# A change to a kernel

A Trainium2 kernel in raw Bass. Each change is traced through the code before it is run; then its result is given, and at the end why.

## The inputs

From the reference program:

~~~python
D_MODEL = 1024
BATCH = 1
SEQ = 256
DEPTH = 2
CHUNK = 64
Q_BLOCK = 128
CONV_WIDTH = 1024
CONV_GROUPS = 16
CONV_K = 3
MLA_HEADS = 16
QK_NOPE = 64
QK_ROPE = 32
V_DIM = 64
Q_LORA = 256
KV_LORA = 128
ROPE_THETA = 10000.0
N_BRANCH = 2
D_FF_DENSE = 2816
N_EXPERTS = 8
TOP_K = 2
D_FF_EXPERT = 1792
N_DENSE = (DEPTH + 1) // 2
N_MOE = DEPTH // 2
EPS = 1e-6
IN_SIZES = (CONV_WIDTH, CONV_WIDTH, CONV_WIDTH, Q_LORA, KV_LORA + QK_ROPE, N_BRANCH * D_MODEL)
IN_COLS = sum(IN_SIZES)
kernel_name = "hybrid_shortconv_mla_moe_trunk"
_drawn_inputs = setup_inputs
def setup_inputs(seed: int = 0) -> dict:
    key = jax.random.key(seed)
    ks = jax.random.split(key, 32)
    def nrm(k, shape, fan_in):
        return jax.random.normal(k, shape, jnp.float32) * (fan_in ** -0.5)
    def gain(k, shape):
        return 1.0 + 0.05 * jax.random.normal(k, shape, jnp.float32)
    x = jax.random.normal(ks[0], (BATCH, SEQ, D_MODEL), jnp.float32)
    offset = jax.random.randint(ks[1], (BATCH,), 0, 64, dtype=jnp.int32) * CHUNK
    positions = offset[:, None] + jnp.arange(SEQ, dtype=jnp.int32)[None, :]
    H = MLA_HEADS
    return {
        "x": x,
        "positions": positions,
        "norm_mix": gain(ks[2], (DEPTH, D_MODEL)),
        "w_in": nrm(ks[3], (DEPTH, D_MODEL, IN_COLS), D_MODEL),
        "b_gate": 0.02 * jax.random.normal(ks[4], (DEPTH, N_BRANCH * D_MODEL), jnp.float32),
        "conv_w": nrm(ks[5], (DEPTH, CONV_K, 1, CONV_WIDTH), CONV_K),
        "w_conv_out": nrm(ks[6], (DEPTH, CONV_WIDTH, D_MODEL), CONV_WIDTH),
        "norm_q": gain(ks[7], (DEPTH, Q_LORA)),
        "norm_kv": gain(ks[8], (DEPTH, KV_LORA)),
        "w_uq": nrm(ks[9], (DEPTH, Q_LORA, H * (QK_NOPE + QK_ROPE)), Q_LORA),
        "w_ukv": nrm(ks[10], (DEPTH, KV_LORA, H * (QK_NOPE + V_DIM)), KV_LORA),
        "w_attn_out": nrm(ks[11], (DEPTH, H * V_DIM, D_MODEL), H * V_DIM),
        "w_mix_out": nrm(ks[12], (DEPTH, D_MODEL, D_MODEL), D_MODEL),
        "norm_ffn": gain(ks[13], (DEPTH, D_MODEL)),
        "dense_w_gate": nrm(ks[14], (N_DENSE, D_MODEL, D_FF_DENSE), D_MODEL),
        "dense_w_up": nrm(ks[15], (N_DENSE, D_MODEL, D_FF_DENSE), D_MODEL),
        "dense_w_down": nrm(ks[16], (N_DENSE, D_FF_DENSE, D_MODEL), D_FF_DENSE),
        "router_w": nrm(ks[17], (N_MOE, D_MODEL, N_EXPERTS), D_MODEL),
        "moe_w_gate": nrm(ks[18], (N_MOE, N_EXPERTS, D_MODEL, D_FF_EXPERT), D_MODEL),
        "moe_w_up": nrm(ks[19], (N_MOE, N_EXPERTS, D_MODEL, D_FF_EXPERT), D_MODEL),
        "moe_w_down": nrm(ks[20], (N_MOE, N_EXPERTS, D_FF_EXPERT, D_MODEL), D_FF_EXPERT),
        "norm_final": gain(ks[21], (D_MODEL,)),
    }
def setup_inputs(seed=0):
    import zlib
    import numpy as np
    out = dict(_drawn_inputs(seed))
    spreads = {}
    factors = {'norm_q': 2.828, 'norm_kv': 3.466}
    for name, (base, spread) in spreads.items():
        noise = np.random.default_rng([zlib.crc32(name.encode()), seed]).standard_normal(out[name].shape)
        drawn = base * np.exp(spread * noise) if base else spread * noise
        out[name] = __import__('jax').numpy.asarray(drawn.astype(out[name].dtype))
    for name, factor in factors.items():
        out[name] = (out[name] * factor).astype(out[name].dtype)
    return out
~~~

## The kernel

This version passes the check below. Parts that the changes do not touch are left out, as marked.

~~~python
from contextlib import ExitStack
import concourse.bass as bass
import numpy as np
from concourse import mybir
F32 = mybir.dt.float32
F32R = mybir.dt.float32r
I32 = mybir.dt.int32
U32 = mybir.dt.uint32
ACT = mybir.ActivationFunctionType
ALU = mybir.AluOpType
AX = mybir.AxisListType.X
ds = bass.ds
# ... lines 13 to 15 left out
S = 256
# ... lines 17 to 20 left out
HEADS, NOPE, ROPE, VD = 16, 64, 32, 64
# ... lines 22 to 31 left out
NB = 512
HB = 256
HC = HB // P
SLOT = 2048
G_CHUNKS = ((0, 3), (3, 3), (6, 2))
COL_B, COL_C, COL_U, COL_LAT, COL_G = 0, D, 2 * D, 3 * D, 3 * D + LAT
BLK_LAT, BLK_CU, BLK_B, BLK_GATE0, BLK_UQ, BLK_UKV, BLK_CONV, BLK_GATE, BLK_CONV1, BLK_ATT, BLK_MIX, MIXER = (
    0, 1, 5, 7, 8, 9, 10, 11, 14, 15, 17, 19)
DENSE = F_DENSE // HB
MIX = (0, MIXER + DENSE)
FFN = (MIXER, 2 * MIXER + DENSE)
SLAB_SIZES = tuple(n * NB for _, n in G_CHUNKS)
# ... lines 44 to 49 left out
def weight_slot(block, j):
    if isinstance(block, int) and (block >= MIX[1] or (block, j) == (MIX[1] - 1, 2)):
        return (j + 1) % 3
    return j
def free_after(block, j):
    return {(MIX[1] - 1, 2): (0, MIX[1]), (MIX[1], 0): (1, MIX[1]), (MIX[1], 1): (2, MIX[1] - 1)}.get((block, j), (j, block))
def raw_value(block, j, first):
    if j == 2:
        return 16 * (block + 1)
    doubled = {MIX[0]: 0, FFN[0]: 0, MIX[1]: DENSE, FFN[1]: DENSE}[first]
    return 16 * (first + doubled) + (32 if first in FFN else 16) * (block - first + 1)
GRANULE_AHEAD = {6 * g + s: (BLK_GATE + g + 1, j) for g in range(2) for s, j in ((2, 0), (4, 1), (6, 2))}
GRANULE_AHEAD.update({14: (BLK_CONV1, 0), HEADS + 2: (BLK_CONV1, 1)})
PAIR_CU, PAIR_B, PAIR_GATE0, PAIR_UQ, PAIR_UKV, PAIR_CONV, PAIR_GATE, PAIR_CONV1, PAIR_ATT, PAIR_MIX, PAIRS = (
# ... lines 64 to 122 left out
def build_trunk(nc, x, positions, norm_mix, w_in, b_gate, conv_w, w_conv_out, norm_q, norm_kv, w_uq, w_ukv,
# ... lines 124 to 126 left out
    with ctx:
# ... lines 128 to 141 left out
        def sem(name):
            return ctx.enter_context(nc.semaphore(name))
        raw, _, h_hi, h_lo = regions(
            [("raw", [P, 2, 3, SLOT])],
            [("raw_pad", [P, H_SLOTS[0], SLOT_W]), ("h_hi", [P, NT, D], F32R), ("h_lo", [P, NT, D], F32R)])
        w_hi = place("w_hi", [P, 3, SLOT], F32R)
        w_lo = place("w_lo", [P, 3, SLOT], F32R)
# ... lines 149 to 152 left out
        ident = place("ident", [P, P])
# ... lines 154 to 165 left out
        small = place("small", [P, 64])
# ... lines 167 to 206 left out
        raw_slot = raw[:, :, :, :].rearrange("p a j (u n) -> p (a j u) n", n=SLOT_W)
        acc = proj[:, 1, :, :].rearrange("p t (c s) -> p (t c) s", s=S)
        hT = mixed[:, :, :].rearrange("p t (c s) -> p (t c) s", s=S)
        bT_hi, bT_lo, w_hi_more, w_lo_more = regions(
            [("bT_hi", [P, KC, S], F32R), ("bT_lo", [P, KC, S], F32R)],
            [("w_hi_more", [P, 2, SLOT_W], F32R), ("w_lo_more", [P, 2, SLOT_W], F32R)])
        qkT, s_buf = mixed[:, 0, NB:2 * NB], mixed[:, 1, NB:NB + 3 * P]
        hi_slot, lo_slot = (
            [(b[:, :, :].rearrange("p j (u n) -> p (j u) n", n=SLOT_W), n) for n in (2, 3, 4, 5, 0, 1)] + [(more, 0), (more, 1)]
            for b, more in ((w_hi, w_hi_more), (w_lo, w_lo_more)))
# ... lines 217 to 225 left out
        raw_in = [sem(f"raw_in{j}") for j in range(3)]
        hi_made = [sem(f"hi_made{j}") for j in range(3)]
        lo_made = [sem(f"lo_made{j}") for j in range(3)]
        used = [sem(f"used{j}") for j in range(3)]
        h_in = [sem(f"h_in{u}") for u in range(2)]
        rows_in, gain_in, bias_in, router_in, pos_in = (sem(n) for n in (
            "rows_in", "gain_in", "bias_in", "router_in", "pos_in"))
        ident_made, consts_made, cols_tr, cols_made = (sem(n) for n in ("ident_made", "consts_made", "cols_tr", "cols_made"))
        row0_in, gain0_tr, gain0_made, first_hi, first_lo = (sem(n) for n in (
            "row0_in", "gain0_tr", "gain0_made", "first_hi", "first_lo"))
        first_in = [sem(f"first_in{c}") for c in range(KC)]
        first_tr, first_aT_hi, first_aT_lo = (sem(n) for n in ("first_tr", "first_aT_hi", "first_aT_lo"))
        sq_act, sq_dve, rstd_made = (sem(n) for n in ("sq_act", "sq_dve", "rstd_made"))
        tr_made, tr_hi, tr_lo = (sem(n) for n in ("tr_made", "tr_hi", "tr_lo"))
        out_made, act_out, dve_out = sem("out_made"), [sem("act_out0"), sem("act_out1")], [sem("dve_out0"), sem("dve_out1")]
        lat_squared, lat_rstd_made, lat_scaled, lat_tr, lat_hi, lat_lo = (sem(n) for n in (
# ... lines 242 to 247 stand in the diff
        gu_made, silu_made, hid_made, hid_tr, hT_hi_made, hT_lo_made, h_new = (sem(n) for n in (
            "gu_made", "silu_made", "hid_made", "hid_tr", "hT_hi_made", "hT_lo_made", "h_new"))
        xn_hi_made, xn_lo_made, chosen_made, ranks_made, iota_made, flag_made, sel_made, x_hi_tr, x_lo_tr, x_hi_in, x_lo_in, selT_tr, selT_in, y_hi_made, y_lo_made, back_made = (
            sem(n) for n in ("xn_hi_made", "xn_lo_made", "chosen_made", "ranks_made", "iota_made", "flag_made", "sel_made", "x_hi_tr", "x_lo_tr",
                             "x_hi_in", "x_lo_in", "selT_tr", "selT_in", "y_hi_made", "y_lo_made", "back_made"))
        e_raw_in = [sem(f"e_raw_in{s}") for s in range(RAW_SLOTS)]
        e_hi_made, e_lo_made, e_used, e_silu_made, e_hid_made, e_hid_tr, e_hT_hi_made, e_hT_lo_made = (sem(n) for n in (
            "e_hi_made", "e_lo_made", "e_used", "e_silu_made", "e_hid_made", "e_hid_tr", "e_hT_hi_made", "e_hT_lo_made"))
        logits_made, lmax_made, lexp_made, rw_scaled, hT_act, hT_dve, ones_made, angle_made, sines_made = (sem(n) for n in (
            "logits_made", "lmax_made", "lexp_made", "rw_scaled", "hT_act", "hT_dve", "ones_made", "angle_made", "sines_made"))
        weighed, squared, var_made, weighted, scaled_act, scaled_dve, h_hi_made, h_lo_made, first_columns, order_made, gates_made, gate_tr, gate_in, e_fold_made, e_folded = (sem(n) for n in (
            "weighed", "squared", "var_made", "weighted", "scaled_act", "scaled_dve", "h_hi_made", "h_lo_made", "first_columns", "order_made", "gates_made", "gate_tr", "gate_in", "e_fold_made", "e_folded"))
        down_made, dve_link, pool_link, stored = (sem(n) for n in ("down_made", "dve_link", "pool_link", "stored"))
# ... lines 261 to 265 left out
        def by_dve(pair, t):
            return pair == PAIR_GATE0 or pair >= PAIR_GATE or (t == 0 and PAIR_UKV <= pair < PAIR_CONV)
        def wait_read(eng, L, pair, t):
            mine = [by_dve(p, t) == by_dve(pair, t) for p in range(PAIRS)]
            eng.wait_ge((dve_out if by_dve(pair, t) else act_out)[t], sum(mine) * L + sum(mine[:pair + 1]))
# ... lines 271 to 292 left out
        def wait_out(eng, L, pair, t):
            if pair == PAIR_UKV and t == 1:
                pair, t = pair + 1, 0
            if t == 0:
                eng.wait_ge(out_made, OUTS * L + 1 + pair + 1)
            else:
                b, j = ((BLK_CU + pair, 2) if pair < PAIR_UQ else (BLK_UQ, pair - PAIR_UQ) if pair < PAIR_UKV else
                        (BLK_UKV, pair - PAIR_UKV - 1) if pair < PAIR_CONV else (BLK_CONV + pair - PAIR_CONV, 2))
                eng.wait_ge(used[j], MIX[L] + b + 1)
        def wait_pair_free(eng, L, pair, t):
            if pair >= 2:
                wait_read(eng, L, pair - 2, t)
# ... lines 305 to 354 left out
        def _(sp):
            loaded_reg = sp.alloc_register("loaded")
            def load(b, j, first, parts, settled=False):
# ... lines 358 to 363 left out
                if settled or b >= 2:
                    sp.wait_ge(lo_made[j], b - 1)
                if settled or b >= 1:
                    sp.wait_ge(raw_in[j], loaded)
                for dst, src in parts:
                    sp.dma_start(dst, src).then_inc(raw_in[j], 16)
            def slot(b, j, n, width):
                return raw[:, b % 2, j, 0:n * width].rearrange("p (c n) -> p c n", n=width)
            def slab(b, first, w, col, width=NB):
                for j, (c0, n) in enumerate(G_CHUNKS):
                    load(b, j, first, [(slot(b, j, n, width), w[:, c0:c0 + n, col:col + width])])
# ... lines 375 to 394 left out
            for L in range(DEPTH):
                B = MIX[L]
                w_in_c = chunks(w_in[L])
                if L == 0:
                    for c, j, at_c in FIRST:
                        if c == 2:
                            input_half(1)
                        sp.dma_start(raw[:, 0, j, at_c * LAT:(at_c + 1) * LAT], w_in_c[:, c, COL_LAT:COL_LAT + LAT]).then_inc(
# ... lines 403 to 424 left out
                else:
                    def expert_loads(r):
# ... lines 427 to 429 left out
                        for i in range(PER_ROUND * r, PER_ROUND * (r + 1)):
# ... lines 431 to 439 left out
                            if RAW_BEFORE[i] is None:
                                s = (i + RAW_SLOTS // 2) % RAW_SLOTS
                                sp.wait_ge(lo_made[s % 6 // 2], MIX[1] + (BLK_MIX, BLK_MIX + 1)[s < RAW_SLOTS // 2] + 1)
# ... lines 443 to 523 left out
        def _(act):
            def hi(b, j, n, first, settled=False):
                act.wait_ge(raw_in[j], raw_value(b, j, first))
                if settled or b >= 1:
                    reader, value = free_after(b, j) if isinstance(b, int) else (j, b)
                    act.wait_ge(used[reader], value)
                act.activation(w_hi[:, weight_slot(b, j), 0:n], raw[:, b % 2, j, 0:n], ACT.Copy).then_inc(hi_made[j], 1)
            def his(L, b):
                first = MIX[L] if b < MIXER else FFN[L]
                for j in range(3 if b < MIXER else 2):
                    hi(MIX[L] + b, j, mixer_sizes(b)[j], first)
# ... lines 535 to 537 left out
            def transposed_hi(use, dst, banks=range(4)):
                for n in banks:
                    act.wait_ge(tr_made, 4 * use + n + 1)
                    act.activation(dst[:, 2 * n:2 * n + 2, :], bank[B_T + n][:, :].rearrange("p (c s) -> p c s", s=S),
                                   ACT.Copy).then_inc(tr_hi, 1)
            def residual_hi(N, use, halves, at_bank=(4, 5, 6, 7)):
                for n in (n for u in halves for n in (2 * u, 2 * u + 1)):
                    act.wait_ge(tr_made, 4 * use + n + 1)
                    for x in range(2):
# ... lines 547 to 552 stand in the diff
                    act.activation(dst(t), bank[2 * (pair % 2) + t][:, :], ACT.Copy,
                                   scale=rstd[2 * L][:, t:t + 1] if pair < PAIR_UQ else 1.0).then_inc(act_out[t], 1)
            def mixer(L):
                B = MIX[L]
                if L == 0:
                    act.wait_ge(gain0_made, 1)
                    for n in range(4):
                        for c, j, at_c in FIRST[2 * n:2 * n + 2]:
                            act.wait_ge(tr_made if c % 2 else first_tr, n + 1)
                            act.activation(aT_hi[:, c, :], bank[T_FIRST[c]][:, 0:S], ACT.Copy,
                                           scale=norm_gain_col(0, c)).then_inc(tr_hi if c % 2 else first_aT_hi, 1)
                            act.wait_ge(raw_in[LAST_OF[c]] if c in LAST_OF else first_in[c], 16)
                            act.activation(w_hi[:, j, at_c * LAT:(at_c + 1) * LAT], raw[:, 0, j, at_c * LAT:(at_c + 1) * LAT],
                                           ACT.Copy).then_inc(hi_made[LAST_OF[c]] if c in LAST_OF else first_hi, 1)
                    hi(B + BLK_CU, 0, SLAB_SIZES[0], B)
                    square_tile(0)
                    for j in (1, 2):
                        hi(B + BLK_CU, j, SLAB_SIZES[j], B)
                else:
                    residual_hi(2, 4, (0,), T_MIXER1)
                    hi(B, 2, LAT_SIZES[2], B)
# ... lines 574 to 577 left out
                for t in range(NT):
                    act.wait_ge((out_made, used[2])[t], (OUTS * L + 1, MIX[L] + BLK_LAT + 1)[t])
# ... lines 580 to 582 left out
                for t in range(NT):
                    act.activation(mixed[:, t, LAT - ROPE:LAT], bank[B_LAT + t][:, LAT - ROPE:LAT], ACT.Copy,
                                   scale=rstd[2 * L][:, t:t + 1]).then_inc(lat_scaled, 1)
                if L == 0:
                    hi(B + BLK_CU + 1, 0, SLAB_SIZES[0], B)
                act.wait_ge(lat_rstd_made, 2 * (L + 1))
                for t in range(NT):
                    for n, (a, b) in enumerate(((0, Q_LORA), (Q_LORA, Q_LORA + KV_LORA))):
                        act.activation(mixed[:, t, a:b], bank[B_LAT + t][:, a:b], ACT.Copy,
# ... lines 592 to 595 left out
                for p in range(6):
                    if L == 0 and p == 0:
                        for j in (1, 2):
                            hi(B + BLK_CU + 1, j, SLAB_SIZES[j], B)
                    elif p < 5:
                        his(L, BLK_CU + p + 1)
                    else:
                        for j in range(2):
                            hi(B + BLK_GATE0, j, SLAB_SIZES[j], B)
                    out_copy(L, PAIR_CU + p, lambda t: proj[:, p // 2, t, p % 2 * NB:(p % 2 + 1) * NB])
                    if p == 1:
                        for c in range(LC):
                            act.wait_ge(lat_tr, 2 * L + (1 if c < 2 else 2))
                            act.activation(lT_hi[:, c, :], bank[B_LT + c // 2][:, c % 2 * S:(c % 2 + 1) * S], ACT.Copy,
                                           scale=latent_gain_col(L, c)).then_inc(lat_hi, 1)
                    if p == 4:
                        for n in range(4):
                            act.wait_ge(z_tr, 4 * L + n + 1)
                            act.activation(zT[:, 2 * n:2 * n + 2, :], bank[B_T + n][:, :].rearrange("p (c s) -> p c s", s=S),
                                           ACT.Copy).then_inc(z_in, 1)
                hi(B + BLK_GATE0, 2, SLAB_SIZES[2], B)
                hi(B + BLK_UQ, 0, UQ_SIZES[0], B)
                for n in range(4):
                    act.wait_ge(prod_made, 4 * L + n + 1)
                    act.activation(bT_hi[:, 2 * n:2 * n + 2, :], acc[:, 2 * n:2 * n + 2, :], ACT.Copy).then_inc(prod_hi, 1)
                for j in (1, 2):
                    hi(B + BLK_UQ, j, UQ_SIZES[j], B)
                act.wait_ge(prod_lo, 4 * (L + 1))
                for j in range(3):
                    hi(B + BLK_UKV, j, UKV_SIZES[j], B)
                    out_copy(L, PAIR_UQ + j, lambda t: q[:, t, j * NB:(j + 1) * NB])
                for c in range(4):
                    wait_out(act, L, PAIR_UKV + c, 1)
                    src = bank[2 * ((PAIR_UKV + c) % 2) + 1][:, :].rearrange("p (h d) -> p h d", d=NOPE + VD)
                    act.activation(k[:, 1, :].rearrange("p (h d) -> p h d", d=QK)[:, 4 * c:4 * c + 4, 0:NOPE],
# ... lines 631 to 643 stand in the diff
                        if n:
                            act.wait_ge(s_made, HEADS * L + n)
                        act.activation(qkT[0:QK, :], bank[B_QK][0:QK, :], ACT.Copy).then_inc(qk_in, 1)
                    if 1 <= n <= HEADS:
                        act.wait_ge(max_made, 2 * (HEADS * L + n))
                        if n >= 2:
                            act.wait_ge(p_tr, HEADS * L + n - 1)
                            act.wait_ge(inv_made, HEADS * L + n - 1)
                        act.activation(p_buf[:, 0:P], s_buf[:, 0:P], ACT.Exp, bias=neg_max[:, 0:1],
                                       accum_out=row_sum[:, 0:1]).then_inc(p_made, 1)
                        act.activation(p_buf[:, P:3 * P], s_buf[:, P:3 * P], ACT.Exp, bias=neg_max[:, 1:2],
                                       accum_out=row_sum[:, 1:2]).then_inc(p_made, 1)
                    if 2 <= n <= HEADS + 1:
# ... lines 657 to 659 left out
                        act.activation(pT[:, :], bank[B_PT][:, 0:3 * P], ACT.Copy).then_inc(p_in, 1)
                    if n == HEADS + 2:
                        transposed_hi(4 * L + 1, aT_hi, (0, 1))
                    if n in GRANULE_AHEAD:
                        b, j = GRANULE_AHEAD[n]
                        hi(B + b, j, SLAB_SIZES[j], B)
                hi(B + BLK_CONV1, 2, SLAB_SIZES[2], B)
                transposed_hi(4 * L + 1, aT_hi, (2, 3))
                hi(B + BLK_ATT, 0, SLAB_SIZES[0], B)
                for t in range(NT):
                    wait_read(act, L, GATE_PAIR[3], t)
                    act.activation(gates[:, t, :], gates[:, t, :], ACT.Sigmoid).then_inc(gate_made, 1)
                    hi(B + BLK_ATT, t + 1, SLAB_SIZES[t + 1], B)
                his(L, BLK_ATT + 1)
                hi(B + BLK_MIX, 0, SLAB_SIZES[0], B)
                transposed_hi(4 * L + 2, bT_hi, (0, 1))
                for j in (1, 2):
                    hi(B + BLK_MIX, j, SLAB_SIZES[j], B)
                transposed_hi(4 * L + 2, bT_hi, (2, 3))
                his(L, BLK_MIX + 1)
                if L == 0:
                    hi(B + MIXER, 0, SLOT, FFN[0])
                    residual_hi(1, 3, (0,))
                    hi(B + MIXER, 1, SLOT, FFN[0])
# ... lines 684 to 691 left out
            def residual_copies(banks):
                for n in banks:
                    act.wait_ge(tr_made, 28 + n + 1)
                    act.activation(hT[:, 2 * n:2 * n + 2, :], bank[B_T + n][:, :].rearrange("p (c s) -> p c s", s=S),
                                   ACT.Copy).then_inc(hT_act, 1)
            def expert_hi(first):
                for m in sorted({SPLIT_OF[first], SPLIT_OF[first + 1]}):
# ... lines 699 to 701 left out
                    if W_BEFORE[i] is None:
                        act.wait_ge(used[min(i // 2, 2)], MIX[1] + BLK_MIX + 2)
                    else:
                        act.wait_ge(e_used, W_BEFORE[i + n - 1] + 1)
                    act.activation(split_of(hi_slot, m), raw_of(i, n), ACT.Copy).then_inc(e_hi_made, 1)
            def silu(F, fb):
                for t in range(NT):
                    act.wait_ge((gu_made, used[1])[t], (fb + 1, F + 1)[t])
                    act.activation(sg[:, t, :], bank[B_GU + t][:, 0:HB], ACT.Silu,
                                   scale=rstd[1][:, t:t + 1]).then_inc(silu_made, 1)
            def hidden_hi(fb, dst=hT_hi):
                act.wait_ge(hid_tr, fb + 1)
                act.activation(dst[:, :, :], bank[B_HT][:, :].rearrange("p (c s) -> p c s", s=S), ACT.Copy).then_inc(hT_hi_made, 1)
# ... lines 715 to 746 left out
            for t in range(NT):
                act.wait_ge(weighed, 2 + t + 1)
                act.activation(xn_hi[:, t, :], hg[:, t, :], ACT.Copy, scale=rstd[3][:, t:t + 1]).then_inc(xn_hi_made, 1)
            act.wait_ge(lmax_made, 1)
            for t in range(NT):
                act.activation(rt[:, t, 5, 0:1], rt[:, t, 4, 0:1], ACT.Exp, scale=rstd[3][:, t:t + 1]).then_inc(lexp_made, 1)
# ... lines 753 to 770 left out
            def sel_transposed(r, p, b):
                act.wait_ge(selT_tr, PAIRS_E * r + p + 1)
                act.activation(selT[:, p % 2, :, :], bank[b][:, :].rearrange("p (x s) -> p x s", s=S), ACT.Copy).then_inc(selT_in, 1)
            def slot_gates(r, p, b):
                act.wait_ge(gate_tr, PAIRS_E * r + p + 1)
                act.activation(slot_gate[:, p % 2, :], bank[b][:, 0:2], ACT.Copy).then_inc(gate_in, 1)
            def fold_low(r, k, banks, part):
# ... lines 778 to 781 left out
                for u in range(2):
                    act.activation(fold[:, u * HN:(u + 1) * HN], bank[banks[u]][:, 0:HN], ACT.Copy).then_inc(e_fold_made, 1)
# ... lines 784 to 792 left out
            def hidden_hi_half(r, k, q, b):
                act.wait_ge(e_hid_tr, 2 * (STEPS * r + k) + q + 1)
                if is_small(k):
                    act.activation(hT_small[k % 2][:, :, 0, :], bank[b][:, 0:HK * SMALL].rearrange("p (c s) -> p c s", s=SMALL),
                                   ACT.Copy).then_inc(e_hT_hi_made, 2)
                else:
                    c0, c1 = ((0, 4), (4, HK))[q]
                    act.activation(hT_hi_buf[:, c0 * P:c1 * P], bank[b][:, 0:(c1 - c0) * P], ACT.Copy).then_inc(e_hT_hi_made, 1)
# ... lines 801 to 809 left out
            def residual_high(r):
                act.wait_ge(h_new, 4 + 4 * (PAIRS_E * r + PAIRS_E - 1))
                act.wait_ge(e_lo_made, h_slots_read(r, H_SLOTS[0:2]))
                for t in range(NT):
                    act.activation(h_hi[:, t, :], h[:, t, :], ACT.Copy).then_inc(h_hi_made, 1)
# ... lines 815 to 865 left out
            def end(r):
# ... lines 867 to 872 left out
                for u in range(2):
                    part = weighted_sum[:, 0, u * NB:(u + 1) * NB]
                    act.activation(part, part, ACT.Copy, scale=rstd[4][:, 0:1]).then_inc(scaled_act, 1)
# ... lines 876 to 879 left out
        def _(dve):
            links = [0]
            def link(*ins):
                for i in ins:
                    links[0] += 1
                    i.then_inc(dve_link, 1)
                dve.wait_ge(dve_link, links[0])
            def lo(b, j, n):
                s = weight_slot(b, j)
# ... lines 889 to 894 stand in the diff
            def square_tile(N):
                wait_residual(dve, N)
                dve.tensor_tensor_reduce(out=xs[:, 1, :], in0=h[:, 1, :], in1=h[:, 1, :], scale=1.0, scalar=0.0,
                                         op0=ALU.mult, op1=ALU.add, accum_out=sq_sum[:, 1:2]).then_inc(sq_dve, 1)
            def end(_):
                dve.wait_ge(gain_in, 32)
                for t in range(NT):
                    for u in range(2):
# ... lines 903 to 905 left out
                        part = slice(u * NB, (u + 1) * NB)
# ... lines 907 to 913 left out
            def transposed_lo(use, dst, dst_hi, banks=range(4)):
                for n in banks:
                    dve.wait_ge(tr_hi, 4 * use + n + 1)
                    dve.tensor_tensor(dst[:, 2 * n:2 * n + 2, :], bank[B_T + n][:, :].rearrange("p (c s) -> p c s", s=S),
                                      dst_hi[:, 2 * n:2 * n + 2, :].bitcast(F32), ALU.subtract).then_inc(tr_lo, 1)
            def residual_lo(N, use, halves, at_bank=(4, 5, 6, 7)):
                for n in (n for u in halves for n in (2 * u, 2 * u + 1)):
                    dve.wait_ge(tr_hi, 4 * use + n + 1)
                    for x in range(2):
                        last = dve.scalar_tensor_tensor(out=aT_lo[:, 2 * n + x, :], in0=bank[at_bank[n]][:, x * S:(x + 1) * S],
                                                        scalar=norm_gain_col(N, 2 * n + x),
                                                        in1=aT_hi[:, 2 * n + x, :].bitcast(F32), op0=ALU.mult, op1=ALU.subtract)
# ... lines 926 to 928 left out
            def rotary_table():
# ... lines 930 to 939 left out
                link(dve.tensor_scalar(turns[:, 2], turns[:, 1], magic, None, ALU.subtract))
# ... lines 941 to 953 left out
            def add_down(t, u):
                dve.wait_ge((down_made, used[2])[u], (1, FFN[0] + DENSE)[u])
                part = h[:, t, u * NB:(u + 1) * NB]
                dve.tensor_tensor(part, part, bank[2 * t + u][:, :], ALU.add).then_inc(h_new, 1)
            def mixer(L):
# ... lines 959 to 965 left out
                if L == 0:
# ... lines 967 to 970 left out
                    for n in range(4):
                        for c, j, at_c in FIRST[2 * n:2 * n + 2]:
                            dve.wait_ge(tr_hi if c % 2 else first_aT_hi, n + 1)
                            dve.scalar_tensor_tensor(out=aT_lo[:, c, :], in0=bank[T_FIRST[c]][:, 0:S],
                                                     scalar=norm_gain_col(0, c), in1=aT_hi[:, c, :].bitcast(F32),
                                                     op0=ALU.mult, op1=ALU.subtract).then_inc(tr_lo if c % 2 else first_aT_lo, 1)
                            if c in LAST_OF:
                                dve.wait_ge(hi_made[j], 1)
# ... lines 979 to 982 left out
                            dve.tensor_tensor(w_lo[:, j, part], raw[:, 0, j, part], w_hi[:, j, part].bitcast(F32),
                                              ALU.subtract).then_inc(lo_made[j] if c in LAST_OF else first_lo, 1)
# ... lines 985 to 1007 left out
                for p in range(6):
                    if L == 0 and p == 0:
                        for j in (1, 2):
                            lo(B + BLK_CU + 1, j, SLAB_SIZES[j])
                    elif p < 5:
                        los(L, BLK_CU + p + 1)
                    if p == 1:
                        for c in range(LC):
                            dve.wait_ge(lat_hi, LC * L + (2 if c < 2 else 3))
                            dve.scalar_tensor_tensor(out=lT_lo[:, c, :], in0=bank[B_LT + c // 2][:, c % 2 * S:(c % 2 + 1) * S],
                                                     scalar=latent_gain_col(L, c),
                                                     in1=lT_hi[:, c, :].bitcast(F32), op0=ALU.mult,
                                                     op1=ALU.subtract).then_inc(lat_lo, 1)
# ... lines 1021 to 1024 left out
                    if p == 4:
# ... lines 1026 to 1028 left out
                        for back in (1, 2):
                            link(*[dve.scalar_tensor_tensor(out=acc[:, c, back:], in0=zT[:, c, 0:S - back], scalar=tap[2 - back][c],
                                                            in1=acc[:, c, back:], op0=ALU.mult, op1=ALU.add) for c in range(KC)])
                            if back == 1:
                                lo(B + BLK_GATE0, 0, SLAB_SIZES[0])
                        for j in (1, 2):
                            lo(B + BLK_GATE0, j, SLAB_SIZES[j])
                lo(B + BLK_UQ, 0, UQ_SIZES[0])
# ... lines 1037 to 1040 left out
                for n in range(4):
                    part = acc[:, 2 * n:2 * n + 2, :]
                    dve.wait_ge(prod_hi, 4 * L + n + 1)
                    dve.tensor_tensor(bT_lo[:, 2 * n:2 * n + 2, :], part, bT_hi[:, 2 * n:2 * n + 2, :].bitcast(F32),
                                      ALU.subtract).then_inc(prod_lo, 1)
                lo(B + BLK_UQ, 1, UQ_SIZES[1])
                dve.wait_ge(bias_in, 32 * (L + 1))
                add_bias(0)
                lo(B + BLK_UQ, 2, UQ_SIZES[2])
                for j in range(3):
                    lo(B + BLK_UKV, j, UKV_SIZES[j])
                for c in range(4):
                    wait_out(dve, L, PAIR_UKV + c, 0)
# ... lines 1054 to 1061 stand in the diff
                    dve.tensor_copy(heads_of(k[:, t, :], QK)[:, :, NOPE:],
                                    k_rope[:, t, :].unsqueeze(1).to_broadcast([P, HEADS, ROPE])).then_inc(heads_ready, 1)
                    wait_read(dve, L, PAIR_UKV - 1, t)
                    q1, q2 = heads_of(q[:, t, :], QK)[:, :, NOPE:NOPE + RH], heads_of(q[:, t, :], QK)[:, :, NOPE + RH:]
                    c_b, s_b = (m[:, t, :].unsqueeze(1).to_broadcast([P, HEADS, RH]) for m in (cos, sin))
                    r = [rope_t[:, n, :, :] for n in range(4)]
                    if t:
                        dve.wait_ge(heads_ready, 6 * L + 3)
                    link(dve.tensor_tensor(r[0], q1, c_b, ALU.mult), dve.tensor_tensor(r[1], q2, s_b, ALU.mult),
                         dve.tensor_tensor(r[2], q1, s_b, ALU.mult), dve.tensor_tensor(r[3], q2, c_b, ALU.mult))
                    dve.tensor_tensor(q1, r[0], r[1], ALU.subtract).then_inc(heads_ready, 1)
                    dve.tensor_tensor(q2, r[2], r[3], ALU.add).then_inc(heads_ready, 1)
                los(L, BLK_GATE)
                for n in range(HEADS + 3):
                    if 2 <= n <= HEADS + 1:
                        dve.wait_ge(p_made, 2 * (HEADS * L + n - 1))
                        if n >= 4:
                            dve.wait_ge(o_in, 2 * (HEADS * L + n - 3))
                        dve.reciprocal(row_inv[n % 2], row_sum).then_inc(inv_made, 1)
                    if 1 <= n <= HEADS:
                        dve.wait_ge(s_made, HEADS * L + n)
                        if n >= 2:
                            dve.wait_ge(p_made, 2 * (HEADS * L + n - 1))
                        link(dve.scalar_tensor_tensor(out=s_buf[:, :], in0=bank[B_S][:, 0:3 * P], scalar=SCALE, in1=mask[:, :],
# ... lines 1086 to 1091 stand in the diff
                        for t in range(NT):
                            dve.tensor_scalar(xs[:, t, (n - 3) * VD:(n - 2) * VD], bank[B_O][:, t * VD:(t + 1) * VD],
                                              row_inv[(n - 1) % 2][:, t:t + 1], None, ALU.mult).then_inc(o_in, 1)
                    if n == HEADS + 2:
# ... lines 1096 to 1102 stand in the diff
                lo(B + BLK_CONV1, 2, SLAB_SIZES[2])
                transposed_lo(4 * L + 1, aT_lo, aT_hi, (2, 3))
                for j in range(3):
                    lo(B + BLK_ATT, j, SLAB_SIZES[j])
                dve.wait_ge(gate_made, NT * (L + 1))
                for t in range(NT):
                    wait_read(dve, L, PAIR_CONV, t)
                link(dve.tensor_tensor(mixed[:, :, 0:NB], mixed[:, :, 0:NB], gates[:, :, 0:NB], ALU.mult))
# ... lines 1111 to 1114 left out
                for j in (0, 1):
                    lo(B + BLK_ATT + 1, j, SLAB_SIZES[j])
                for u in range(2):
# ... lines 1118 to 1123 left out
                    if u == 0:
                        lo(B + BLK_ATT + 1, 2, SLAB_SIZES[2])
                        lo(B + BLK_MIX, 0, SLAB_SIZES[0])
                        transposed_lo(4 * L + 2, bT_lo, bT_hi, (0, 1))
                        lo(B + BLK_MIX, 1, SLAB_SIZES[1])
                lo(B + BLK_MIX, 2, SLAB_SIZES[2])
                transposed_lo(4 * L + 2, bT_lo, bT_hi, (2, 3))
# ... lines 1131 to 1135 left out
                def weigh(u):
                    for t in range(NT):
                        wait_read(dve, L, PAIR_MIX + u, t)
                        part = slice(u * NB, (u + 1) * NB)
                        dve.tensor_tensor(hg[:, t, part], h[:, t, part], gain[:, part], ALU.mult).then_inc(weighed, 1)
                for j in (0, 1):
                    lo(B + BLK_MIX + 1, j, SLAB_SIZES[j])
                add_mixed(0)
                lo(B + BLK_MIX + 1, 2, SLAB_SIZES[2])
                if L == 0:
                    lo(B + MIXER, 0, SLOT)
# ... lines 1147 to 1150 left out
                else:
# ... lines 1152 to 1159 left out
                    dve.tensor_copy(shift[:, 0:SMALL], ident[:, SMALL:P]).then_inc(ones_made, 1)
                    dve.tensor_scalar(shift[:, SMALL:P], ident[:, 0:SMALL], 0.0, None, ALU.mult).then_inc(ones_made, 1)
                    dve.tensor_copy(ident_r[:, :], ident[:, :]).then_inc(ones_made, 1)
# ... lines 1163 to 1170 left out
            def expert_lo(first):
                for m in sorted({SPLIT_OF[first], SPLIT_OF[first + 1]}):
                    i, n = SPLITS[m]
                    dve.wait_ge(e_hi_made, m + 1)
                    dve.tensor_tensor(split_of(lo_slot, m), raw_of(i, n), split_of(hi_slot, m).bitcast(F32),
                                      ALU.subtract).then_inc(e_lo_made, 1)
# ... lines 1177 to 1181 left out
            def hidden_lo(fb, dst=hT_lo, dst_hi=hT_hi):
                dve.wait_ge(hT_hi_made, fb + 1)
                dve.tensor_tensor(dst[:, :, :], bank[B_HT][:, :].rearrange("p (c s) -> p c s", s=S),
                                  dst_hi[:, :, :].bitcast(F32), ALU.subtract).then_inc(hT_lo_made, 1)
# ... lines 1186 to 1224 left out
            dve.tensor_tensor(df[:, :, 0:1], mx[:, :, 1:2], mx[:, :, 0:1], ALU.subtract).then_inc(lmax_made, 1)
            def split_tokens(t):
                dve.wait_ge(xn_hi_made, t + 1)
                dve.scalar_tensor_tensor(out=xn_lo[:, t, :], in0=hg[:, t, :], scalar=rstd[3][:, t:t + 1],
                                         in1=xn_hi[:, t, :].bitcast(F32), op0=ALU.mult, op1=ALU.subtract).then_inc(xn_lo_made, 1)
# ... lines 1230 to 1247 left out
            def gate_weights():
# ... lines 1249 to 1256 left out
                dve.tensor_copy(small[:, 34:35], gate_sorted[:, 0, 0:1]).then_inc(gates_made, 1)
# ... lines 1258 to 1266 left out
            def count_overflow():
# ... lines 1268 to 1271 left out
                dve.tensor_copy(flag[:, :], small[:, 40:41]).then_inc(flag_made, 1)
            def output_lo(E):
                e = E % EXPERTS
                hi_of, lo_of = y_of[e % 2]
                for u in range(2):
                    part = slice(u * NB, (u + 1) * NB)
                    dve.wait_ge(y_hi_made, 2 * E + u + 1)
                    dve.scalar_tensor_tensor(out=lo_of[:, part], in0=bank[B_Y[u]][:, :], scalar=slot_gate[:, e // 2 % 2, e % 2:e % 2 + 1],
                                             in1=hi_of[:, part].bitcast(F32), op0=ALU.mult, op1=ALU.subtract).then_inc(y_lo_made, 1)
# ... lines 1281 to 1294 left out
            def hidden_lo_half(r, k, q, b):
                dve.wait_ge(e_hT_hi_made, 2 * (STEPS * r + k) + q + 1)
                if is_small(k):
                    dve.tensor_tensor(hT_small[k % 2][:, :, 1, :], bank[b][:, 0:HK * SMALL].rearrange("p (c s) -> p c s", s=SMALL),
                                      hT_small[k % 2][:, :, 0, :].bitcast(F32), ALU.subtract).then_inc(e_hT_lo_made, 2)
                    return
                c0, c1 = ((0, 4), (4, HK))[q]
                dve.tensor_tensor(hT_lo_buf[:, c0 * P:c1 * P], bank[b][:, 0:(c1 - c0) * P],
                                  hT_hi_buf[:, c0 * P:c1 * P].bitcast(F32), ALU.subtract).then_inc(e_hT_lo_made, 1)
            def residual_low(r):
                for t in range(NT):
# ... lines 1306 to 1308 left out
                    dve.tensor_tensor(h_lo[:, t, :], h[:, t, :], h_hi[:, t, :].bitcast(F32), ALU.subtract).then_inc(h_lo_made, 1)
# ... lines 1310 to 1364 left out
            end_or_more_rounds(dve, over[0], experts, end)
        @block.tensor
        def _(pe):
            def product(dst, x_hi, x_lo, b_hi, b_lo, start, stop):
                pe.matmul(dst, x_hi, b_hi, start=start, stop=False)
                pe.matmul(dst, x_hi, b_lo, start=False, stop=False)
                return pe.matmul(dst, x_lo, b_hi, start=False, stop=stop)
            def tile(m, c, t):
# ... lines 1373 to 1385 stand in the diff
                            wait_pair_free(pe, L, pair, t)
                        last = product(bank[2 * (pair % 2) + t][:, :], tile(x_hi, c0 + c, t), tile(x_lo, c0 + c, t),
                                       w(L, j, c, NB, NB, w_hi), w(L, j, c, NB, NB, w_lo), c0 + c == 0, c0 + c == KC - 1)
                        if j == 2 and t == 0 and c == nc_ - 1:
                            last.then_inc(out_made, 1)
                    last.then_inc(used[j], 1)
                    if j == 0 and after_granule_0 is not None:
                        after_granule_0()
            def transpose_tokens(src, use, halves=(0, 1), at_bank=(4, 5, 6, 7)):
                for u in halves:
                    for n in (2 * u, 2 * u + 1):
                        for c in (2 * n, 2 * n + 1):
                            for t in range(NT):
                                last = pe.transpose(bank[at_bank[n]][:, (c % 2) * S + t * P:(c % 2) * S + (t + 1) * P],
                                                    src(t)[:, c * P:(c + 1) * P], ident[:, :])
                        last.then_inc(use, 1)
            def keep_busy(b, n):
                for _ in range(n):
                    pe.transpose(bank[b][:, 0:P], ident[:, :], ident[:, :])
            def transpose_input(u):
                pe.wait_ge(h_in[u], 16)
                for c in range(4 * u, 4 * u + 4):
                    for t in range(NT):
                        last = pe.transpose(bank[T_FIRST[c]][:, t * P:(t + 1) * P], h[:, t, c * P:(c + 1) * P], ident[:, :])
# ... lines 1410 to 1416 left out
            def mixer(L):
                if L == 0:
                    keep_busy(B_LAT + 1, 8)
                    pe.wait_ge(row0_in, 16)
                    pe.transpose(bank[7][:, 0:KC], row0[:, :], ident[0:KC, 0:KC]).then_inc(gain0_tr, 1)
                    transpose_input(0)
                    keep_busy(B_LAT + 1, 8)
                for j, (c0, nc_) in enumerate(G_CHUNKS):
                    if L:
                        pe.wait_ge(lo_made[j], MIX[L] + BLK_LAT + 1)
                    for c in range(nc_):
                        if L == 0 and c0 + c in LAST_OF:
                            pe.wait_ge(lo_made[j], 1)
# ... lines 1430 to 1434 left out
                        if L == 0 and c0 + c == 4:
                            pe.wait_ge(rows_in, 16 * 5)
                            pe.transpose(bank[3][:, 0:NCOL], rowc[:, :], ident[0:NCOL, 0:NCOL]).then_inc(cols_tr, 1)
# ... lines 1438 to 1444 left out
                        for t in range(NT):
                            last = product(bank[B_LAT + t][:, 0:LAT], tile(aT_hi, c0 + c, t), tile(aT_lo, c0 + c, t),
                                           w(L, j, c, LAT, LAT, w_hi), w(L, j, c, LAT, LAT, w_lo), c0 + c == 0, c0 + c == KC - 1)
                            if c0 + c == KC - 1 and t == 0:
                                last.then_inc(out_made, 1)
                    last.then_inc(used[j], 1)
                for p in range(6):
# ... lines 1452 to 1458 left out
                    slab(L, BLK_CU + p, PAIR_CU + p, aT_hi, aT_lo)
                    if p == 1:
                        pe.wait_ge(lat_scaled, 6 * (L + 1))
                        for c in range(LC):
                            for t in range(NT):
                                last = pe.transpose(bank[B_LT + c // 2][:, c % 2 * S + t * P:c % 2 * S + (t + 1) * P],
                                                    mixed[:, t, c * P:(c + 1) * P], ident[:, :])
# ... lines 1466 to 1472 left out
                slab(L, BLK_GATE0, PAIR_GATE0, aT_hi, aT_lo, after_granule_0=transpose_b)
                for j in range(3):
                    pe.wait_ge(lo_made[j], MIX[L] + BLK_UQ + 1)
                    for t in range(NT):
                        wait_pair_free(pe, L, PAIR_UQ + j, t)
                        for c in range(2):
                            last = product(bank[2 * ((PAIR_UQ + j) % 2) + t][:, :], tile(lT_hi, c, t), tile(lT_lo, c, t),
                                           w(L, j, c, NB, NB, w_hi), w(L, j, c, NB, NB, w_lo), c == 0, c == 1)
                        if t == 0:
                            last.then_inc(out_made, 1)
                    last.then_inc(used[j], 1)
                for c, (j, n) in enumerate(((0, 0), (0, 1), (1, 0), (2, 0))):
                    pe.wait_ge(lo_made[j], MIX[L] + BLK_UKV + 1)
                    for t in range(NT):
                        wait_pair_free(pe, L, PAIR_UKV + c, t)
                        last = product(bank[2 * ((PAIR_UKV + c) % 2) + t][:, :], tile(lT_hi, 2, t), tile(lT_lo, 2, t),
                                       w(L, j, n, NB, NB, w_hi), w(L, j, n, NB, NB, w_lo), True, True)
                        if t == 0:
                            last.then_inc(out_made, 1)
# ... lines 1492 to 1498 stand in the diff
                        b, s = BLK_GATE + g, n % GATE_SLOTS
                        for c in range((4 * s + 2) // 3, (4 * s + 6) // 3):
                            j = c // 3
                            if c % 3 == 0:
                                pe.wait_ge(lo_made[j], MIX[L] + b + 1)
                            for t in range(NT):
                                if c == 0:
                                    wait_pair_free(pe, L, PAIR_GATE + g, t)
                                last = product(bank[2 * ((PAIR_GATE + g) % 2) + t][:, :], tile(aT_hi, c, t), tile(aT_lo, c, t),
                                               w(L, j, c % 3, NB, NB, w_hi), w(L, j, c % 3, NB, NB, w_lo), c == 0, c == KC - 1)
                                if c == KC - 1 and t == 0:
                                    last.then_inc(out_made, 1)
                            if c in (2, 5, 7):
                                last.then_inc(used[j], 1)
                    if n < HEADS:
# ... lines 1514 to 1520 left out
                        for m, src in enumerate((q, k)):
                            for t in range(NT):
                                last = pe.transpose(bank[B_QK][0:QK, m * S + t * P:m * S + (t + 1) * P],
                                                    src[:, t, n * QK:(n + 1) * QK], ident[:, :])
# ... lines 1525 to 1533 left out
                    if 2 <= n <= HEADS + 1:
# ... lines 1535 to 1537 left out
                        for m in range(3):
                            last = pe.transpose(bank[B_PT][:, m * P:(m + 1) * P], p_buf[:, m * P:(m + 1) * P], ident[:, :])
# ... lines 1540 to 1553 left out
                def half(src, u, sem_ready, value):
                    def transposes():
                        pe.wait_ge(sem_ready, value)
# ... lines 1557 to 1563 left out
            def gate_up(F, fb, j, between_tiles=None):
                pe.wait_ge(lo_made[j], F + 1)
# ... lines 1566 to 1575 left out
                last.then_inc(used[j], 1)
# ... lines 1577 to 1582 left out
            def down(F, fb, start, between_tiles=None):
                pe.wait_ge(hT_lo_made, fb + 1)
                pe.wait_ge(lo_made[2], F + 1)
# ... lines 1586 to 1590 left out
                last.then_inc(used[2], 1)
# ... lines 1592 to 1597 left out
            def last_down(F, fb):
                last_tile = (False, True, hT_last_hi, hT_last_lo, weight_slot(F, 2))
                pe.wait_ge(hT_lo_made, fb + 1)
                pe.wait_ge(lo_made[2], F + 1)
# ... lines 1602 to 1607 left out
                down_tile(1, 1, *last_tile).then_inc(used[2], 1)
# ... lines 1609 to 1836 left out
~~~

## The check

Each version is built for the chip and then run in the instruction-level simulator with its race detector on. The run must end, and the outputs must be finite and agree with the reference within bounds. A version can fail by a data race, a semaphore race, a deadlock, NaN or inf, wrong values, a read of memory that it has not written, or a refusal by the build. The simulator fills memory that was never written with NaN and refuses most reads of bytes that still belong to an earlier tile. The race detector takes semaphore waits and drains, with what follows from them, as order. Queue order serves between TensorE's matmuls and transposes, except in the row-tile case below; on another engine it does not order a compute instruction's write after an earlier compute instruction's read, whatever the distance. It also counts as data races, when nothing orders them, two engines on one PSUM bank and 32-partition quadrant, reads included; two matmuls from different row tiles of one tiling mode into one bank and quadrant; and two Pool instructions in which different Q7 cores both read or both write the same 16 partitions, the cores being counted from each operand's start partition. A wait on an engine's compute instruction covers its earlier compute instructions. Most reads of SBUF or PSUM bytes last written under another tensor's name are refused, padding included.

## Change 1, to the kernel above

~~~diff
--- before.py
+++ after.py
@@ -242,6 +242,7 @@
             "lat_squared", "lat_rstd_made", "lat_scaled", "lat_tr", "lat_hi", "lat_lo"))
         z_made, z_tr, z_in, b_tr, prod_made, prod_hi, prod_lo = (sem(n) for n in (
             "z_made", "z_tr", "z_in", "b_tr", "prod_made", "prod_hi", "prod_lo"))
+        conv_hi, conv_lo = sem("conv_hi"), sem("conv_lo")
         heads_ready, kv_act, qk_tr, qk_in, s_made, max_made, p_made, p_tr, p_in, o_made, o_in = (sem(n) for n in (
             "heads_ready", "kv_act", "qk_tr", "qk_in", "s_made", "max_made", "p_made", "p_tr", "p_in", "o_made", "o_in"))
         inv_made, gate_made, m_made = (sem(n) for n in ("inv_made", "gate_made", "m_made"))
@@ -547,6 +548,12 @@
                         last = act.activation(aT_hi[:, 2 * n + x, :], bank[at_bank[n]][:, x * S:(x + 1) * S], ACT.Copy,
                                               scale=norm_gain_col(N, 2 * n + x))
                     last.then_inc(tr_hi, 1)
+            def conv_first_hi(L, part):
+                b, cols_of = MIX[L] + BLK_CONV, (slice(0, NB), slice(NB, SLAB_SIZES[0]))[part]
+                act.wait_ge(raw_in[0], raw_value(b, 0, MIX[L]))
+                reader, value = free_after(b, 0)
+                act.wait_ge(used[reader], value)
+                act.activation(w_hi[:, weight_slot(b, 0), cols_of], raw[:, b % 2, 0, cols_of], ACT.Copy).then_inc((conv_hi, hi_made[0])[part], 1)
             def out_copy(L, pair, dst):
                 for t in range(NT):
                     wait_out(act, L, pair, t)
@@ -631,13 +638,14 @@
                                    src[:, :, 0:NOPE], ACT.Copy).then_inc(kv_act, 1)
                     act.activation(v[:, 1, :].rearrange("p (h d) -> p h d", d=VD)[:, 4 * c:4 * c + 4, :],
                                    src[:, :, NOPE:], ACT.Copy).then_inc(act_out[1], 1)
-                    if c == 0:
-                        hi(B + BLK_CONV, 0, SLAB_SIZES[0], B)
+                    if c < 2:
+                        conv_first_hi(L, c)
                 for j in (1, 2):
                     hi(B + BLK_CONV, j, SLAB_SIZES[j], B)
                 his(L, BLK_GATE)
                 act.wait_ge(heads_ready, 6 * (L + 1))
                 out_copy(L, PAIR_CONV, lambda t: mixed[:, t, 0:NB])
+                act.activation(small[:, 60:61], ident[:, 0:1], ACT.Exp)
                 for n in range(HEADS + 3):
                     if n < HEADS:
                         act.wait_ge(qk_tr, HEADS * L + n + 1)
@@ -889,6 +897,12 @@
                 dve.wait_ge(hi_made[j], b + 1)
                 dve.tensor_tensor(w_lo[:, s, 0:n], raw[:, b % 2, j, 0:n], w_hi[:, s, 0:n].bitcast(F32),
                                   ALU.subtract).then_inc(lo_made[j], 1)
+            def conv_first_lo(L, part):
+                b, cols_of = MIX[L] + BLK_CONV, (slice(0, NB), slice(NB, SLAB_SIZES[0]))[part]
+                dve.wait_ge((conv_hi, hi_made[0])[part], (L + 1, b + 1)[part])
+                s = weight_slot(b, 0)
+                dve.tensor_tensor(w_lo[:, s, cols_of], raw[:, b % 2, 0, cols_of], w_hi[:, s, cols_of].bitcast(F32),
+                                  ALU.subtract).then_inc((conv_lo, lo_made[0])[part], 1)
             def los(L, b):
                 for j in range(3 if b < MIXER else 2):
                     lo(MIX[L] + b, j, mixer_sizes(b)[j])
@@ -1054,8 +1068,8 @@
                     src = heads_of(bank[2 * ((PAIR_UKV + c) % 2)][:, :], NOPE + VD)
                     link(dve.tensor_copy(heads_of(k[:, 0, :], QK)[:, 4 * c:4 * c + 4, 0:NOPE], src[:, :, 0:NOPE]))
                     dve.tensor_copy(heads_of(v[:, 0, :], VD)[:, 4 * c:4 * c + 4, :], src[:, :, NOPE:]).then_inc(dve_out[0], 1)
-                    if c == 2:
-                        lo(B + BLK_CONV, 0, SLAB_SIZES[0])
+                    if c in (1, 2):
+                        conv_first_lo(L, c - 1)
                 for j in (1, 2):
                     lo(B + BLK_CONV, j, SLAB_SIZES[j])
                 for t in range(NT):
@@ -1086,6 +1100,9 @@
                                                       op0=ALU.mult, op1=ALU.add))
                         dve.reduce_max(neg_max[:, 0:1], s_buf[:, 0:P], AX, negate=True).then_inc(max_made, 1)
                         dve.reduce_max(neg_max[:, 1:2], s_buf[:, P:3 * P], AX, negate=True).then_inc(max_made, 1)
+                        if n - 1 in GRANULE_AHEAD:
+                            b, j = GRANULE_AHEAD[n - 1]
+                            lo(B + b, j, SLAB_SIZES[j])
                     if n >= 3:
                         dve.wait_ge(o_made, HEADS * L + n - 2)
                         dve.wait_ge(inv_made, HEADS * L + n - 2)
@@ -1096,7 +1113,7 @@
                         transposed_lo(4 * L + 1, aT_lo, aT_hi, (0, 1))
                     if n in (GATE_SLOTS, 2 * GATE_SLOTS):
                         add_bias(n // GATE_SLOTS)
-                    if n in GRANULE_AHEAD:
+                    if n == HEADS + 2:
                         b, j = GRANULE_AHEAD[n]
                         lo(B + b, j, SLAB_SIZES[j])
                 add_bias(3)
@@ -1373,13 +1390,19 @@
                 return m[:, c, t * P:(t + 1) * P]
             def w(L, j, c, n, width, m):
                 return m[:, weight_slot(MIX[L], j), c * width:c * width + n]
-            def slab(L, b, pair, x_hi, x_lo, use=None, after_granule_0=None):
+            def slab(L, b, pair, x_hi, x_lo, use=None, after_granule_0=None, first_chunk=None):
                 for j, (c0, nc_) in enumerate(G_CHUNKS):
-                    pe.wait_ge(lo_made[j], MIX[L] + b + 1)
-                    by_chunk = use is not None and j < 2
+                    split_off = j == 0 and first_chunk is not None
+                    if split_off:
+                        pe.wait_ge(first_chunk, L + 1)
+                    else:
+                        pe.wait_ge(lo_made[j], MIX[L] + b + 1)
+                    by_chunk = use is not None and j < 2 or split_off
                     order = [(c, t) for c in range(nc_) for t in range(NT)] if by_chunk else [
                         (c, t) for t in range(NT) for c in range(nc_)]
                     for c, t in order:
+                        if split_off and (c, t) == (1, 0):
+                            pe.wait_ge(lo_made[j], MIX[L] + b + 1)
                         if use is not None and t == 0:
                             pe.wait_ge(tr_lo, 4 * use + (c0 + c) // 2 + 1)
                         if j == 0 and c == 0:
@@ -1492,7 +1515,7 @@
                     if c:
                         last.then_inc(used[j], 1)
                 pe.wait_ge(prod_lo, 4 * (L + 1))
-                slab(L, BLK_CONV, PAIR_CONV, bT_hi, bT_lo)
+                slab(L, BLK_CONV, PAIR_CONV, bT_hi, bT_lo, first_chunk=conv_lo)
                 for n in range(HEADS + 3):
                     if n < 3 * GATE_SLOTS:
                         g = n // GATE_SLOTS
~~~

### Trace

1. Hunks in order.
- Two semaphores, `conv_hi` and `conv_lo`.
- ACT helper `conv_first_hi`: casts block BLK_CONV granule 0 in two column parts (0:512, 512:1536) of `w_hi`, incrementing `conv_hi` and then `hi_made[0]`.
- ACT UKV loop calls it at c = 0 and 1 instead of one `hi` at c = 0.
- ACT gets an extra Exp from `ident[:, 0:1]` into `small[:, 60:61]`.
- DVE helper `conv_first_lo`: the same two parts into `w_lo`, incrementing `conv_lo` and then `lo_made[0]`.
- DVE calls it at c = 1, 2 instead of one `lo` at c = 2.
- DVE attention loop: granule-ahead `lo` moves to iteration key+1, after the two `reduce_max`; key 18 stays at n = 18.
- PE `slab` gets `first_chunk`, and the BLK_CONV slab passes `conv_lo`.

2. Columns. `SLAB_SIZES[0]` = 3·512 = 1536, so the parts are 512 and 1024 wide. PE's chunk c is read by `w(L, j, c, NB, NB, ...)` at columns c·512. Chunk 0 lies wholly in part 0, chunks 1 and 2 in part 1. The slot is `weight_slot(b, 0)` in both helpers and `weight_slot(MIX[L], 0)` in PE. For L=0, b = 10 gives 0; for L=1 any block from MIX[1] gives (0+1)%3 = 1. They agree. The operands are the same SBUF tensors and dtypes as in `hi`/`lo`, merely narrower, and the source `raw[:, b % 2, 0, cols_of]` is the same buffer half that the load filled.

3. Are the two `w_hi` writes behind the previous readers? Each part waits `raw_in[0]` at `raw_value(b, 0, MIX[L])` and `used[reader]` from `free_after(b, 0)`, which falls to the default (0, b). `used[0] >= b` means that PE ended UKV granule 0. PE increments it `if c:` at c = 1, after both column blocks n = 0, 1 of granule 0. PE itself read `w_lo` only after `lo_made`, so DVE's old read of `w_hi` is also behind this. ACT's new write is ordered.

4. DVE parts. Part 0 waits `conv_hi >= L+1`, part 1 `hi_made[0] >= b+1`. Both increments ride on the ACT write itself, and ACT had passed `used[0]`, so DVE's write into `w_lo` follows PE's old reads too. Counts: `hi_made[0]` and `lo_made[0]` still get one increment for this block, from part 1. `conv_hi` and `conv_lo` get one per layer, at 1 and 2. Each has a single producer and the waits ask for 1 and 2, so no other increment can meet them. SP's reload of raw half b%2 waits on a `lo_made[0]` count that includes part 1, and a wait on DVE's part 1 covers DVE's earlier part 0.

5. Can the UKV phase lock up? ACT at c=0 waits for PE's c=1 (used[0]). PE's c=1 needs the banks of pair UKV−1, read by ACT's `out_copy` before this loop. ACT at c=1 needs the same used[0], already met. DVE c=0 copies out with no wait on the new semaphores. DVE c=1 copies out, increments `dve_out[0]`, then waits `conv_hi`, which came after ACT c=0. PE c=2 needs pair UKV+0 read by DVE c=0 and ACT c=0; the ACT read's `act_out[1]` is issued before `conv_first_hi`. PE c=3 needs pair UKV+1 read, and both copies precede the part calls. DVE c=2 then takes part 1 from ACT c=1. Every wait points to earlier work; the chain is acyclic.

6. PE slab for BLK_CONV, j=0: `split_off` is true, `pe.wait_ge(first_chunk, L + 1)`, `by_chunk` true. The order is (0,0),(0,1),(1,0),(1,1),(2,0),(2,1). At (1,0) comes the wait `lo_made[0] >= MIX[L]+BLK_CONV+1`. So chunk 0 reads part 0 after `conv_lo`, and chunks 1, 2 read after part 1. `wait_pair_free` runs at c == 0 for each t. The two tiles use different banks 2·(pair%2)+t, so alternating them opens no two groups in one bank: `start` is c0+c == 0 for each bank's own first matmul. `used[0]` is incremented on (2,1), the last. For j = 1, 2 `split_off` is false and `use` is None, so the order is as it was; `out_made` still comes at j=2, t=0, c=1. For other calls `first_chunk` is None, and `use is not None and j < 2 or split_off` equals the old expression. While PE reads chunk 0, ACT and DVE write only columns from 512 up: disjoint.

7. Moved granules. GRANULE_AHEAD keys: 2, 4, 6, 8, 10, 12, 14, 18. With n−1 as key the calls come at n = 3, 5, 7, 9, 11, 13, 15, all within 1..16, the enclosing block. Key 18 is handled by `n == HEADS + 2`. None is lost or doubled, and the order per j is unchanged: j=0 blocks 12, 13, 14; j=1 12, 13, then CONV1 at 18; j=2 12, 13.

8. Does PE starve? Slot arithmetic: s=0 reads c 0,1; s=1 c 2; s=2 c 3; s=3 c 4,5; s=4 c 6; s=5 c 7. Waits fall at s = 0, 2, 4. Key 2 (block 12, j 0) is now made at DVE n=3 and wanted by PE at n=6; key 4 at 5, wanted at 8; key 6 at 7, wanted at 10; 8, 10, 12 at 9, 11, 13, wanted at 12, 14, 16; key 14 at 15, wanted after the loop. DVE's n=3 asks `s_made` of 3, three heads of scores, which PE needs no gate granule from n=6 to give. Three iterations of margin remain each time.

9. Does DVE at n, now waiting `hi_made` before its o part, wait on something that needs that o part? ACT issues that `hi` at the end of its iteration n−1. That iteration waits `max_made` up to 2·(n−1), from DVE's n−1, and the P transpose of head n−3. Its `used` comes from PE slots before n−1: key 2 from s=1, key 4 from s=3, key 6 from s=5. The o part at DVE n frees head n−3's output; ACT's n−1 copies the probabilities of that same head and so precedes it. PE's own output matmuls and their `o_in` waits stand in left-out lines, but an output for head n−3 or earlier can need freeing only of head n−4, done at DVE n−1. No cycle. `max_made` of this n is incremented before the `lo`, so ACT's exponent at n is not held up.

10. The Exp. Input `ident` is fp32 in SBUF, values 0 or 1, so the result is finite (1 or e). ACT has no printed direct wait on it, but ACT has waited `first_tr`/`tr_made` from PE transposes that use `ident`; PE's own wait is in left-out lines, as for every transpose. Output column 60 is within [P, 64]. Printed uses of `small` are 34:35 and 40:41. Other uses stand in left-out lines, so a clash at column 60 cannot be shown. The layer-1 write follows the layer-0 one through many cross-engine waits: ACT waits on `p_tr`, which follows PE's wait on ACT's later `p_made`. Nothing printed reads the column.

11. Names: of `b, j` rebound in the DVE and ACT loops, `j` is reassigned by later `for j` loops before use, and `b` is not read after them. The builder sees both helpers defined before `mixer` runs. `conv_lo` and `conv_hi` are made at build level and visible to all blocks. With these two semaphores the count stays, by the printed names, below the 256 on the core, of which some are reserved.

12. Weighing. No fault was found. The riskiest new access is PE's early read of chunk 0 in `w_hi`/`w_lo`, closed by `pe.wait_ge(first_chunk, L + 1)` with part 0 on `conv_lo`, and for the rest by the `lo_made[j]` wait at (1, 0). What remains open is an unseen user of `small[:, 60:61]`. The forecast is a pass.

Verdict before the run: it passes the check (chance of passing: 90 in 100).

### Result

The version passed the check. It also gave the right result on a Trainium2 chip.

## Why change 1 passed

A near version failed with a data race:

~~~text
RaceCondition: Single-core race (core 0)
WRITE(w_hi_53) without proper synchronization with prior op READ(w_hi_53) which is DVE instruction #446, but this WRITE is only synchronized with DVE instructions through #444.
Prior Instruction I-10657 : DVE TensorTensor wait:S[hi_made2]>=40 out=[dt.float32r@w_lo_54_set:[[6144, 128], [1, 512]]] in=[dt.float32@raw_49_set+10240:[[12288, 128], [1, 512]], dt.float32@w_hi_53_set:[[6144, 128], [1, 512]]] op=AluOpType.subtract  update:S[lo_made2]++1
[cut]
~~~

From that version to this one:

~~~diff
--- before.py
+++ after.py
@@ -552,6 +552,7 @@
                 b, cols_of = MIX[L] + BLK_CONV, (slice(0, NB), slice(NB, SLAB_SIZES[0]))[part]
                 act.wait_ge(raw_in[0], raw_value(b, 0, MIX[L]))
-                act.wait_ge(used[0], b)
-                act.activation(w_hi[:, 0, cols_of], raw[:, b % 2, 0, cols_of], ACT.Copy).then_inc((conv_hi, hi_made[0])[part], 1)
+                reader, value = free_after(b, 0)
+                act.wait_ge(used[reader], value)
+                act.activation(w_hi[:, weight_slot(b, 0), cols_of], raw[:, b % 2, 0, cols_of], ACT.Copy).then_inc((conv_hi, hi_made[0])[part], 1)
             def out_copy(L, pair, dst):
                 for t in range(NT):
@@ -900,5 +901,6 @@
                 b, cols_of = MIX[L] + BLK_CONV, (slice(0, NB), slice(NB, SLAB_SIZES[0]))[part]
                 dve.wait_ge((conv_hi, hi_made[0])[part], (L + 1, b + 1)[part])
-                dve.tensor_tensor(w_lo[:, 0, cols_of], raw[:, b % 2, 0, cols_of], w_hi[:, 0, cols_of].bitcast(F32),
+                s = weight_slot(b, 0)
+                dve.tensor_tensor(w_lo[:, s, cols_of], raw[:, b % 2, 0, cols_of], w_hi[:, s, cols_of].bitcast(F32),
                                   ALU.subtract).then_inc((conv_lo, lo_made[0])[part], 1)
             def los(L, b):
~~~

The easiest place to break is the w_hi/w_lo slot in the second layer. `weight_slot` returns j in the first layer (save for granule 2 of its last block, 29), but (j + 1) % 3 from MIX[1] = 30 on (DENSE = 2816 // 256 = 11). At BLK_CONV, b = 40, granule 0 belongs in slot 1, and slot 0 holds granule 2 of UKV. `conv_first_hi` and `conv_first_lo` both take the slot from `weight_slot(b, 0)`, as PE's `w` does through `weight_slot(MIX[L], j)`.

The near version wrote slot 0 always. Its wait, `used[0]` at b, is what `free_after(b, 0)` also gives here, so the slot is the difference that matters. The message fits: `hi_made2 >= 40` is block 39 = MIX[1] + BLK_UKV, and raw offset 10240 = 5·2048 is half 1, granule 2. DVE #446 is reading slot 0 for that granule's `lo`. `used[0]` shows only that granule 0 was consumed; the order through #444 is likely that granule's `lo`. The writer is not named; ACT's `conv_first_hi` is likely.

The rule, from the code and the message: the wait must cover the last readers of the slot actually written. With slot 1 those are granule 0's readers: PE, and DVE through `lo_made[0]`.

The trace in hindsight. The forecast was right. Step 2 decided it: slot 0 in the first layer and slot 1 in the second, in both helpers and in PE. Step 3 adds that `used[0] >= b` covers granule 0's readers. Step 12 called PE's early chunk read the riskiest access, while the near version broke at the slot. Step 9's output-freeing argument rested on left-out lines, and step 10 could not see every user of `small[:, 60:61]`; the passing run settles both for the check.

To carry over. When a cast is split into parts with its own helper, check that each part takes its buffer slot from the same layer-dependent mapping as the readers, and that its wait covers the last readers of that very slot in every layer.
